# A change to a kernel

A Trainium2 kernel in raw Bass. Each change is traced through the code before it is run; then its result is given, and at the end why.

## The inputs

From the reference program:

~~~python
D_MODEL = 2048
BATCH = 1
SEQ = 512
DEPTH = 1
D_MIX = D_MODEL
HEAD_DIM = 64
RWKV_WIDTH = D_MIX // 2
FOX_WIDTH = D_MIX - RWKV_WIDTH
RWKV_HEADS = RWKV_WIDTH // HEAD_DIM
FOX_HEADS = FOX_WIDTH // HEAD_DIM
DECAY_LORA = max(32, int(round(1.8 * D_MODEL ** 0.5 / 32)) * 32)
ICLR_LORA = max(32, int(round(1.8 * D_MODEL ** 0.5 / 32)) * 32)
GATE_LORA = max(32, int(round(0.6 * D_MODEL ** 0.8 / 32)) * 32)
RWKV_COLS = 3 * RWKV_WIDTH + DECAY_LORA + ICLR_LORA + GATE_LORA
FOX_COLS = 3 * FOX_WIDTH + FOX_HEADS
N_IN = RWKV_COLS + FOX_COLS
D_FF = -(-(8 * D_MODEL) // (3 * 256)) * 256
PLE_DIM = 256
BLOCK_Q = 128
RMS_EPS = 1e-6
GN_EPS = 64e-5
kernel_name = "rwkv7_fox_hybrid_layer"
~~~

The reference program's inputs, by name, type and shape:

~~~text
x: float32 [1, 512, 2048]
p: float32 [1, 1, 512, 256]
attn_norm_g: float32 [1, 2048]
w_in: float32 [1, 2048, 6608]
shift_mu: float32 [1, 3520]
w0: float32 [1, 1024]
w2: float32 [1, 96, 1024]
a0: float32 [1, 1024]
a2: float32 [1, 96, 1024]
g2: float32 [1, 256, 1024]
k_k: float32 [1, 1024]
k_a: float32 [1, 1024]
r_k: float32 [1, 16, 64]
lnx_g: float32 [1, 1024]
lnx_b: float32 [1, 1024]
q_norm_g: float32 [1, 64]
k_norm_g: float32 [1, 64]
fgate_b: float32 [1, 16]
w_out: float32 [1, 2048, 2048]
ffn_norm_g: float32 [1, 2048]
w_gate: float32 [1, 2048, 5632]
w_up: float32 [1, 2048, 5632]
w_down: float32 [1, 5632, 2048]
ple_proj: float32 [1, 256, 2048]
ple_norm_g: float32 [1, 2048]
ple_gate_norm_g: float32 [1, 2048]
ple_gate_w: float32 [1, 2048, 2048]
ple_gate_b: float32 [1, 2048]
~~~

## The kernel

This version passes the check below. Parts that the changes do not touch are left out, as marked.

~~~python
import math
import concourse.bass as bass
from concourse import mybir
F32 = mybir.dt.float32
F32R = mybir.dt.float32r
BF16 = mybir.dt.bfloat16
U32 = mybir.dt.uint32
ALU = mybir.AluOpType
ACT = mybir.ActivationFunctionType
AX = mybir.AxisListType
P = 128
SEQ = 512
D_MODEL = 2048
KT = D_MODEL // P
HALF = KT // 2
# ... lines 16 to 20 left out
LORA_SLABS = 4
GROUP_SLABS = 12
# ... lines 23 to 31 left out
LATE_SLABS = LATE * OUT_SLABS // KT
# ... lines 33 to 37 left out
N_PROJ = N_FFN + CHUNKS * CHUNK_SLABS
PROJ_SLABS = 2
# ... lines 40 to 46 stand in the diff
NC = SEQ // CH
ROUND_AT, SUBTRACT_AT = ((0, 8), (0, 3)), ((0, 8), (2, 4))
ITEMS_START, ITEM_STEPS = 5, 5
TAIL_TILES = [*range(6), *range(8, 14), 6, 7, 14, 15]
# ... lines 51 to 65 stand in the diff
    PAR[_name] = (sum(w for _, w in PAR.values()), _width)
N_PAR = sum(w for _, w in PAR.values())
MU_K, MU_R, MU_V, K_K, K_A, R_K, W0, A0, LN_G, LN_B = range(10)
NG_PAR = 10
def after(eng, sem, value):
    if not (isinstance(value, int) and value <= 0):
        eng.wait_ge(sem, value)
def layer(nc, d):
    sems = {}
    def S(name):
        if name not in sems:
            sems[name] = nc.alloc_semaphore(name)
        return sems[name]
    scratch = {}
    def own_wait(eng, place=1):
# ... lines 81 to 83 left out
        elif eng.engine == mybir.EngineType.Pool:
            nc.gpsimd.tensor_tensor(t[:, place:place + 1], t[:, 0:1], t[:, 0:1], ALU.add)
        else:
            nc.scalar.activation(t[:, 1:2], t[:, 0:1], ACT.Copy)
    f32 = lambda name, shape: nc.dram_tensor(name, shape, F32)
    y_dram = f32("y_scratch", [KT, P, SEQ]).ap()
    c_dram = f32("c_scratch", [2, 16, SEQ]).ap()
# ... lines 91 to 99 stand in the diff
    raw = sb("raw", [P, 2, HALF * P])
    w_hi = sb("w_hi", [P, 4, HALF * P], F32R)
    w_lo = sb("w_lo", [P, 4, HALF * P], F32R)
# ... lines 103 to 112 left out
    at[0] = first
# ... lines 114 to 122 left out
    at[0] = first
# ... lines 124 to 128 left out
    at[0] = shared
# ... lines 130 to 135 left out
    rstd_h = sb("rstd_h", [P, SEQ])
    at[0] = shared
# ... lines 138 to 141 left out
    u_t = sb("u_t", [P, SEQ + 1])
    t1 = sb("t1", [P, SEQ])
    t2 = sb("t2", [P, SEQ])
# ... lines 145 to 156 left out
    at[0] = last_keys
    cf = sb("cf", [P, 2, SEQ])
    at[0] = overlay
    acc_x = sb("acc_x", [P, 2, SEQ])
    at[0] = overlay
# ... lines 162 to 166 left out
    at[0] = after_keys
# ... lines 168 to 171 left out
    at[0] = after_keys + 4 * 4 * NC * CH
# ... lines 173 to 175 left out
    at[0] = after_keys + 4 * 2 * NC * CH
# ... lines 177 to 181 left out
    at[0] = after_keys
    x_raw = sb("x_raw", [P, KT, SEQ])
    sqx = sb("sqx", [P, 4, SEQ])
    after_start = at[0]
    at[0] = after_probs
# ... lines 187 to 189 left out
    bonus = sb("bonus", [P, 2, SEQ])
# ... lines 191 to 197 left out
    g_par = sb("g_par", [P, 2, NG_PAR])
    st_scale = sb("st_scale", [P, 2, NC])
# ... lines 200 to 205 stand in the diff
        a, w = PAR[name]
        return par[:, a:a + w]
    def const(c, n=P):
        return consts[:, c:c + n]
# ... lines 210 to 214 left out
    raw_landed = [S("raw_landed_first_half"), S("raw_landed_second_half")]
    hi_ready, lo_ready, weights_used = S("hi_ready"), S("lo_ready"), S("weights_used")
    tile_evacuated = S("tile_evacuated")
    ring_slots = lambda n_par, half: 2 * n_par + half
    def load_slab(sp, n, src, cols=(HALF * P, HALF * P), start=0):
        for half in range(2):
            after(sp, lo_ready, 2 * n + half - 1)
            sp.dma_start(raw[:, half, 0:cols[half]], src[:, start + sum(cols[:half]):start + sum(cols[:half + 1])]
                         ).then_inc(raw_landed[half], 16)
    def round_slab(act, n, par2, cols=(HALF * P, HALF * P), halves=(0, 1)):
        for half in halves:
            act.wait_ge(raw_landed[half], 16 * (n + 1))
            after(act, weights_used, 2 * n + half - 3)
            nc.scalar.activation(w_hi[:, ring_slots(par2, half), 0:cols[half]], raw[:, half, 0:cols[half]],
                                 ACT.Copy).then_inc(hi_ready, 1)
    def subtract_slab(dve, n, par2, cols=(HALF * P, HALF * P), halves=(0, 1)):
        for half in halves:
            dve.wait_ge(hi_ready, 2 * n + half + 1)
            s = ring_slots(par2, half)
            nc.vector.tensor_tensor(w_lo[:, s, 0:cols[half]], raw[:, half, 0:cols[half]],
                                    w_hi[:, s, 0:cols[half]].bitcast(F32), ALU.subtract).then_inc(lo_ready, 1)
# ... lines 236 to 242 left out
    def multiply_slab(pe, n, par2, x_hi, x_lo, kts=(HALF, HALF), side=None, bank=None, input_ready=None, used=None):
# ... lines 244 to 246 left out
        kt = 0
        for half in range(2):
# ... lines 249 to 266 left out
    def both_heads(out, weights, moving, start, stop, done=None, cross=False):
        for h in range(2):
            ins = nc.tensor.matmul(out[hp(h + cross)], weights[hp(h)], moving[hp(h)], start=start, stop=stop,
# ... lines 270 to 275 stand in the diff
        if kind == 0 and kt == 8:
            if ft == 0:
# ... lines 278 to 280 left out
                if not (isinstance(g, int) and g == 0):
# ... lines 282 to 286 left out
            nc.tensor.matmul(aux[:], w2a2[0:LORA, 0, tok(ft)], tanh_w[0:LORA, :], start=True, stop=True
                             ).then_inc(S("z_done"), 1)
        if kind == 0 and kt == 10:
            pe.wait_ge(S("sigmoid_z_ready"), f + 1)
            nc.tensor.matmul(aux[:], w2a2[0:LORA, 1, tok(ft)], xa_t[0:LORA, :], start=True, stop=True
                             ).then_inc(S("a_done"), 1)
        if kind == 1 and kt == 5:
# ... lines 294 to 303 stand in the diff
        pe.wait_ge(S("v_mixed"), f + 1)
        pe.wait_ge(S("bonus_ready"), f + 1)
        yield
        for c in range(NC):
            both_heads(aux[:, chunk(c)], t2[:, chunk(c)], ident, True, True, S("v_turned") if c == NC - 1 else None)
    def pe_fox_values(pe, g, ft):
        pe.wait_ge(tile_evacuated, LORA_SLABS + GROUP_SLABS * g + GROUP_SLABS - 1 + ft)
        for tt in range(TT):
# ... lines 312 to 331 stand in the diff
    def pe_finish(pe, s, kt, gp):
        if s != 0:
            return
        if kt in (1, 2):
            ft = kt - 1
            pe.wait_ge(S("Y_ready"), NC * gp + NC)
            nc.tensor.matmul(mean_bank[ft][:], const(C_BLK), AR[:, ft, 1, :], start=True, stop=True
# ... lines 339 to 342 left out
        if kt in (4, 5):
# ... lines 344 to 347 left out
        if kt in (7, 9):
# ... lines 349 to 540 left out
    def act_rwkv_prep(act, s, kt, g):
        ft, kind = s // 3, s % 3
        f = 2 * g + ft
        gp_col = lambda c: g_par[:, ft, c:c + 1]
        if kind == 0 and kt == 8:
            act.wait_ge(S("z_done"), f + 1)
            act.wait_ge(S("g_par_landed"), 16 * (g + 1))
            nc.scalar.activation(sg_t[:], aux[:], ACT.Sigmoid, bias=gp_col(W0)).then_inc(S("sigmoid_z_ready"), 1)
        if kind == 0 and kt == 10:
            act.wait_ge(S("a_done"), f + 1)
            nc.scalar.activation(a_t[:], aux[:], ACT.Sigmoid, bias=gp_col(A0)).then_inc(S("a_ready"), 1)
# ... lines 552 to 561 left out
        if kind == 1 and kt == 1:
            act.wait_ge(S("k_mixed"), f + 1)
            nc.scalar.activation(t1[:], t2[:], ACT.Square, scale=gp_col(K_K)).then_inc(S("k_square_ready"), 1)
        if kind == 1 and kt == 6:
            act.wait_ge(S("k_sum_ready"), f + 1)
# ... lines 567 to 576 stand in the diff
    def act_values(act, g, ft):
        act.wait_ge(S("v_turned"), 2 * (2 * g + ft + 1))
        nc.scalar.activation(v_st[:, :, ft, :], aux[:].rearrange("p (t c) -> p t c", t=NC), ACT.Copy
                             ).then_inc(S("v_st_ready"), 1)
    def act_fox_values(act, gf, ft):
        act.wait_ge(S("fox_v_turned"), gf + 1)
# ... lines 583 to 598 stand in the diff
            act_fox_values(act, 2 * g, 0)
    def act_finish(act, s, kt, gp):
# ... lines 601 to 604 left out
        if kt in (2, 3):
# ... lines 606 to 638 left out
    def act_recurrence(act, s, kt, g):
        st = slot_of(s, kt)
        c, k = chain_step(st)
        if st in X_SLOTS:
            m = X_SLOTS.index(st)
            for half in range(2):
                act.wait_ge(S("X_done"), 2 * (4 * g + 2 * m + half + 1))
                nc.scalar.activation(X_t[:, half * NC:(half + 1) * NC, :], by_chunk(level_bank[half][:]), ACT.Copy
                                     ).then_inc(S("X_ready"), 1)
        if k == 0:
            act.wait_ge(S("R0_done"), 2 * (NC * g + c + 1))
            if c == 0:
                act.wait_ge(S("B_turned"), 2 * ((NC - 1) * g + 1))
            nc.scalar.activation(R0_t[:], by_chunk(b3[:, 0:2 * CH]), ACT.Copy).then_inc(S("R0_ready"), 1)
            if c == 0:
                act_turned_B(act, g, c)
                act_turned_K(act, g, c)
        if k == U_AT:
            act.wait_ge(S("U_done"), 2 * (NC * g + c + 1))
            nc.scalar.activation(U_t[:], by_chunk(b7[:, 0:2 * CH]), ACT.Copy).then_inc(S("U_ready"), 1)
            if c < NC - 2:
                act_turned_B(act, g, c + 1)
        if k == STATE_AT:
            act.wait_ge(S("Y_done"), 2 * (NC * g + c + 1))
            nc.scalar.activation(AR[:, :, 1, chunk(c)], by_chunk(y_bank[c % 2][:, 0:2 * CH]), ACT.Copy
                                 ).then_inc(S("Y_ready"), 1)
            if c < NC - 2:
                act_turned_K(act, g, c + 1)
    def act_turned_B(act, g, c):
        act.wait_ge(S("B_turned"), 2 * ((NC - 1) * g + c + 1))
        nc.scalar.activation(bk_tok[:, c % 2, 0], by_chunk(b3[:, 2 * CH:4 * CH]), ACT.Copy
                             ).then_inc(S("B_tok_ready"), 1)
    def act_turned_K(act, g, c):
        act.wait_ge(S("K_turned"), 2 * ((NC - 1) * g + c + 1))
        nc.scalar.activation(bk_tok[:, c % 2, 1], by_chunk(b7[:, 2 * CH:4 * CH]), ACT.Copy
                             ).then_inc(S("K_tok_ready"), 1)
# ... lines 675 to 686 stand in the diff
            dve.wait_ge(S("fox_v_turned"), 2 * g)
        evacuate(dve, n, psum[(s - 1) % 2]).then_inc(tile_evacuated, 1)
        if kind == 1:
# ... lines 690 to 697 stand in the diff
        if kind == 0:
            if ft == 1:
                dve.wait_ge(S("v_turned"), 2 * f)
            after(dve, S("bonus_v_ready"), f)
            nc.vector.scalar_tensor_tensor(out=t2[:], in0=t1[:], scalar=gp_col(MU_K), in1=u_t[:, 1:SEQ + 1],
                                           op0=ALU.mult, op1=ALU.add).then_inc(S("k_mixed"), 1)
        if kind == 1:
            if ft == 0 and not (isinstance(g, int) and g == 0):
                dve.wait_ge(S("y_rwkv_stored"), 32 * g)
            nc.vector.scalar_tensor_tensor(out=AR[:, ft, 1, :], in0=t1[:], scalar=gp_col(MU_R),
                                           in1=u_t[:, 1:SEQ + 1], op0=ALU.mult, op1=ALU.add
                                           ).then_inc(S("r_mixed"), 1)
            dve.wait_ge(S("r_mixed"), f + 1)
            nc.vector.scalar_tensor_tensor(out=t1[:], in0=AR[:, ft, 1, :], scalar=gp_col(R_K), in1=t2[:],
# ... lines 712 to 723 stand in the diff
        gp_col = lambda c: g_par[:, ft, c:c + 1]
        if kind == 0 and kt == 9:
            dve.wait_ge(S("sigmoid_z_ready"), f + 1)
            after(dve, S("R_ready"), f)
            for c in range(NC):
                ins = nc.vector.tensor_tensor_scan(d_t[:, chunk(c)], ones[:, 0:CH], sg_t[:, chunk(c)], 0.0, ALU.mult,
# ... lines 730 to 735 left out
            nc.vector.tensor_tensor(d3, d3, mid[:].unsqueeze(2).to_broadcast([P, NC, CH]), ALU.subtract
                                    ).then_inc(S("d_ready"), 1)
# ... lines 738 to 743 stand in the diff
        if kind == 1 and kt == 9:
            dve.wait_ge(S("k_rnorm_ready"), f + 1)
            dve.wait_ge(S("decays_ready"), f + 1)
            nc.vector.scalar_tensor_tensor(out=t1[:], in0=t2[:], scalar=gp_col(K_K), in1=t1[:],
                                           op0=ALU.mult, op1=ALU.mult).then_inc(S("key_step"), 1)
            dve.wait_ge(S("key_step"), 6 * f + 1)
            nc.vector.scalar_tensor_tensor(out=AR[:, ft, 0, :], in0=t1[:], scalar=-1.0, in1=sg_t[:],
                                           op0=ALU.mult, op1=ALU.mult).then_inc(S("key_step"), 1)
        if kind == 1 and kt == 10:
            dve.wait_ge(S("key_step"), 6 * f + 2)
            nc.vector.tensor_tensor(t1[:], t1[:], a_t[:], ALU.mult).then_inc(S("key_step"), 1)
            dve.wait_ge(S("key_step"), 6 * f + 3)
            nc.vector.tensor_tensor(B_t[:, ft, :], t1[:], pi_t[:], ALU.mult).then_inc(S("key_step"), 1)
# ... lines 757 to 762 left out
        if kind == 1 and kt == 12:
            dve.wait_ge(S("key_step"), 6 * f + 6)
            nc.vector.tensor_tensor(K_t[:, ft, :], t2[:], pi_t[:], ALU.mult).then_inc(S("K_ready"), 1)
    def dve_arrival_fox(dve, s, g):
        n = LORA_SLABS + GROUP_SLABS * g + s - 1
        c = s - 7
        if c >= 1:
            if c <= 4:
                dve.wait_ge(S("fox_qk_ready"), 4 * g + c)
# ... lines 772 to 780 stand in the diff
                ps = slice(HD * hh, HD * hh + HD)
                ins = nc.vector.scalar_tensor_tensor(out=dst[0:HD, 2 * (c % 2) + hh, :], in0=u_t[ps, 1:SEQ + 1],
                                                     scalar=gain[ps, :], in1=t2[ps, :], op0=ALU.mult, op1=ALU.mult)
# ... lines 784 to 787 left out
        if kt in (1, 2):
# ... lines 789 to 793 left out
        if kt in (7, 10):
# ... lines 795 to 804 left out
        if kt in (8, 11):
# ... lines 806 to 810 left out
    def dve_attention(dve, s, kt, gp):
# ... lines 812 to 822 left out
        if q is not None and q % (2 * TT) == 2 * TT - 1:
            j = q // TT
            dve.wait_ge(S("pv_done"), 4 * gp + j + 1)
# ... lines 826 to 832 stand in the diff
        st = slot_of(s, kt)
        if st == LN_SLOT:
            nc.vector.tensor_copy(ln_par[:], g_par[:, :, LN_G:LN_B + 1]).then_inc(S("ln_kept"), 1)
# ... lines 836 to 860 left out
        if last_step == SB - 2 + SB % 2:
            dve.wait_ge(S("solve_step"), 28 * g + 28)
            nc.vector.tensor_tensor(solved[:, 0], block_t[:], const(C_I16, SB * SB).rearrange("p (r c) -> p r c", c=SB),
                                    ALU.add).then_inc(S("blocks_solved"), 1)
# ... lines 865 to 893 left out
    def pool_rwkv_prep(pool, s, kt, g):
        if s % 3 == 0 and kt == 11:
            pool.wait_ge(S("d_ready"), 2 * g + s // 3 + 1)
            nc.gpsimd.tensor_tensor(sg_t[:], d_t[:], sg_t[:], ALU.subtract).then_inc(S("d_prev_ready"), 1)
    def pool_attention(pool, s, kt, gp):
        q = attention_item(s, kt, "scale")
        if q is not None:
# ... lines 901 to 903 left out
            nc.gpsimd.tensor_scalar(probs[:, q % 2, 0:n], probs[:, q % 2, 0:n], small[:, 12 + q % 2:13 + q % 2],
                                    1.0, ALU.mult, ALU.mult).then_inc(S("probs_normed"), 1)
# ... lines 906 to 915 left out
        half, p = divmod(c, NC // 2)
# ... lines 917 to 931 left out
    def dve_arrival_lora(dve, m):
# ... lines 933 to 938 left out
        evacuate(dve, m, lora_bank[m]).then_inc(tile_evacuated, 1)
        dve.wait_ge(S("shift_ready"), m + 1)
# ... lines 941 to 948 left out
        if m == 0:
# ... lines 950 to 954 left out
            nc.vector.scalar_tensor_tensor(out=cf[fs, 1, :], in0=cf[fs, 0, :], scalar=-1.0, in1=cf[fs, 0, :],
                                           op0=ALU.mult, op1=ALU.max).then_inc(S("forget_step"), 1)
            dve.wait_ge(S("forget_log_step"), 2)
            nc.vector.scalar_tensor_tensor(out=cf[fs, 1, :], in0=cf[fs, 0, :], scalar=0.0, in1=cf[fs, 1, :],
                                           op0=ALU.min, op1=ALU.subtract).then_inc(S("forget_step"), 1)
# ... lines 960 to 967 left out
            nc.vector.tensor_scalar(cf[fs, 1, :], cf[fs, 0, :], -1.0, None, ALU.mult).then_inc(S("c_ready"), 1)
    def act_arrival_lora(act, m):
        if m == 0:
            act.wait_ge(S("lora_mixed"), 1)
            nc.scalar.activation(tanh_w[0:LORA, :], t2[0:LORA, :], ACT.Tanh).then_inc(S("tanh_ready"), 1)
# ... lines 973 to 977 left out
        if m >= 2:
            act.wait_ge(S("lora_mixed"), m)
            nc.scalar.activation(sig_g[:, m - 2, :], t2[:], ACT.Sigmoid).then_inc(S("sig_g_ready"), 1)
    def pool_arrival_lora(pool, m):
        pool.wait_ge(tile_evacuated, m + 1)
        nc.gpsimd.tensor_tensor(t1[:], u_t[:, 0:SEQ], u_t[:, 1:SEQ + 1], ALU.subtract).then_inc(S("shift_ready"), 1)
    def hn_steps(gain):
# ... lines 985 to 996 left out
        def on_pool(pool, idx):
            pool.wait_ge(S("h_squared"), idx + 1)
            nc.gpsimd.tensor_tensor(acc_h[:], acc_h[:], sq_s[:], ALU.add).then_inc(S("h_summed"), 1)
# ... lines 1000 to 1025 left out
    slab_of = lambda g, s: LORA_SLABS + GROUP_SLABS * g + s
    ffn_base = lambda c: N_FFN + CHUNK_SLABS * c
    down_base = lambda c: N_FFN + CHUNK_SLABS * c + 2 * CF
    with nc.Block() as block:
        @block.sync
        def _(sp):
            sp.dma_start(par[:], d["params"]).then_inc(S("par_landed"), 16)
            x_quarter = lambda i: d["xT"][4 * i:4 * i + 4].rearrange("k p t -> p k t")
            for i in range(KT // 2):
                if i in (0, 2):
                    half = i // 2
                    sp.dma_start(raw[:, half, :], d["w_mix"][0][:, half * HALF * P:(half + 1) * HALF * P]
                                 ).then_inc(raw_landed[half], 16)
                sp.dma_start(x_raw[:, 2 * i:2 * i + 2, :], d["xT"][2 * i:2 * i + 2].rearrange("k p t -> p k t")
                             ).then_inc(S(f"x_landed_{i}"), 16)
            load_slab(sp, 1, d["w_mix"][1])
            sp.dma_start(ones[:], d["consts"][:, C_ONE:C_ONE + P]).then_inc(S("ones_landed"), 16)
            sp.dma_start(ccol[:], d["consts"][:, C_COL:C_COL + 8]).then_inc(S("ones_landed"), 16)
            sp.dma_start(consts[:], d["consts"]).then_inc(S("consts_landed"), 16)
            sp.dma_start(id16[:], d["id16"]).then_inc(S("consts_landed"), 16)
            def load_params(g):
                sp.dma_start(g_par[:], d["g_params"][g]).then_inc(S("g_par_landed"), 16)
            def load_lora(g):
                for i, w in enumerate(("w2", "a2")):
# ... lines 1050 to 1114 left out
            sp.wait_ge(tile_evacuated, N_OUT)
# ... lines 1116 to 1118 left out
            for i in range(4):
                sp.dma_start(h_t[:, 4 * i:4 * i + 4, :], x_quarter(i)).then_inc(S(f"x_landed_{i}"), 16)
# ... lines 1121 to 1143 left out
        def _(pe):
            for n in range(LORA_SLABS):
                def side(kt):
                    if n == 2 and kt == HALF:
                        pe.wait_ge(S("consts_landed"), 32)
# ... lines 1149 to 1174 left out
            for i in range(EARLY):
                for j in range(2):
                    tail(2 * i + j)
                    if i == 0:
                        pe.wait_ge(tile_evacuated, N_OUT - 1 + j)
# ... lines 1180 to 1197 left out
            for u in range(LATE_SLABS):
                n = N_LATE + u
                for r in range(LATE):
# ... lines 1201 to 1203 left out
                    if o < 2:
                        pe.wait_ge(tile_evacuated, N_LATE - 1 + o)
# ... lines 1206 to 1240 left out
            for u in range(PROJ_SLABS):
                for r in range(PROJ_TILES):
                    tile = N_PROJ + PROJ_TILES * u + r
                    pe.wait_ge(tile_evacuated, tile - 1)
# ... lines 1245 to 1250 left out
                if u == 0:
                    pe.wait_ge(S("h_summed"), 2 * KT + 2)
                    pe.wait_ge(S("norm_ready"), NORM_FFN)
                    nc.tensor.matmul(aux[:], ones[:], acc_h[:], start=True, stop=True).then_inc(S("norm_summed"), 1)
            def gate_slab(o, j, first):
                def side(kt):
                    if first and kt == 15:
                        pe.wait_ge(S("e_summed"), KT)
                        pe.wait_ge(S("norm_ready"), NORM_GATE)
# ... lines 1260 to 1270 left out
        def _(act):
            act.wait_ge(S("par_landed"), 16)
            nc.scalar.activation(scratch[mybir.EngineType.Activation][:, 0:2], par[:, 0:2], ACT.Copy)
            for kt in range(KT):
                if kt in (0, 6):
                    round_slab(act, 0, 0, halves=(kt // 6,))
                if kt == 12:
                    round_slab(act, 1, 1, halves=(0,))
                act.wait_ge(S(f"x_landed_{kt // 2}"), 16)
                nc.scalar.activation(in_hi[:, kt, :], x_raw[:, kt, :], ACT.Copy, scale=gain_of("attn_g")[:, kt:kt + 1]
                                     ).then_inc(S("in_hi_ready"), 1)
            round_slab(act, 1, 1, halves=(1,))
            for kt in range(KT):
                if kt in (8, 12):
                    round_slab(act, 2, 0, halves=(kt // 12,))
                if kt >= 4:
                    act.wait_ge(S("x_summed_dve" if kt % 2 == 0 else "x_summed_pool"), kt // 2 - 1)
                nc.scalar.activation(sqx[:, kt % 4, :], x_raw[:, kt, :], ACT.Square
                                     ).then_inc(S("x_squared_even" if kt % 2 == 0 else "x_squared_odd"), 1)
            def rstd(dst, norm):
                act.wait_ge(S("norm_summed"), norm)
                nc.scalar.activation(dst[:], aux[:], ACT.Ln, scale=1.0 / D_MODEL, bias=cb(CB_RMS)
                                     ).then_inc(S("norm_logged"), 1)
                act.wait_ge(S("norm_logged"), norm)
                nc.scalar.activation(dst[:], dst[:], ACT.Exp, scale=-0.5).then_inc(S("norm_ready"), 1)
            act.wait_ge(S("ones_landed"), 32)
            round_slab(act, 3, 1)
            rstd(rstd_x, NORM_X)
            act_arrival_lora(act, 0)
            round_slab(act, 4, 0)
            act_arrival_lora(act, 1)
            act_arrival_lora(act, 2)
            def group(g, gp):
                for s in range(GROUP_SLABS):
                    if s == 0 and gp is None:
                        act_arrival_lora(act, LORA_SLABS - 1)
                    for kt in range(KT):
                        if s < 6:
                            if gp is not None:
                                act_attention(act, s, kt, gp)
# ... lines 1311 to 1324 stand in the diff
                    act.wait_ge(S("o_ready"), 2 * (GROUPS - 1) + i - 13)
                if i == EARLY:
                    act.wait_ge(weights_used, 2 * N_OUT)
                nc.scalar.activation(in_hi[:, i, :], tail_source(i), ACT.Copy).then_inc(S("in_hi_ready"), 1)
            round_slab(act, N_OUT + 1, 1, halves=(0,))
# ... lines 1330 to 1358 left out
            def gate_up_pair(c, i, last):
                for j in range(2):
# ... lines 1361 to 1363 left out
                    if j == 0:
                        act.wait_ge(tile_evacuated, n + 1)
                        nc.scalar.activation(silu_s[:], gate_s[:], ACT.Silu).then_inc(S("silu_ready"), 1)
                    else:
                        act.wait_ge(S("act_product_ready"), t + 1)
                        nc.scalar.activation(act_hi[:, i, :], up_s[:], ACT.Copy).then_inc(S("act_hi_ready"), 1)
# ... lines 1370 to 1376 left out
            for k in range(2):
                nc.scalar.activation(p_hi[:, k, :], p_raw[:, k, :], ACT.Copy).then_inc(S("p_hi_ready"), 1)
# ... lines 1379 to 1381 left out
            pairs(act, CF, lambda i, last: gate_up_pair(CHUNKS - 1, i, last))
            pairs(act, OUT_SLABS // 2, lambda i, last: down_pair(CHUNKS - 1, i, last, True))
# ... lines 1384 to 1397 stand in the diff
                if isinstance(o, int) and o == 0:
                    rstd(rstd_e, NORM_E)
                act.wait_ge(tile_evacuated, TILE_GATE + o + 1)
# ... lines 1401 to 1410 left out
        def _(dve):
# ... lines 1412 to 1434 left out
            nc.vector.tensor_scalar(qg8[:], gain_of("q_g"), HD ** -0.5, None, ALU.mult).then_inc(S("q_gain_ready"), 1)
            dve.wait_ge(S("ones_landed"), 32)
            dve.wait_ge(S("consts_landed"), 32)
# ... lines 1438 to 1447 left out
            def group(g, gp):
                for s in range(GROUP_SLABS):
# ... lines 1450 to 1458 left out
                    for kt in range(KT):
                        if s < 6:
# ... lines 1461 to 1472 stand in the diff
                nc.vector.tensor_tensor(in_lo[:, i, :], tail_source(i), in_hi[:, i, :].bitcast(F32), ALU.subtract
                                        ).then_inc(S("in_ready"), 1)
            subtract_slab(dve, N_OUT + 1, 1, halves=(0,))
            for i in range(AHEAD):
                cut(i)
            dve_arrival_fox(dve, GROUP_SLABS, GROUPS - 1)
            def add_to_residual(o, n, j):
                dve.wait_ge(weights_used, 2 * n + 2)
                nc.vector.tensor_tensor(h_t[:, o, :], h_t[:, o, :], psum[j][:], ALU.add).then_inc(tile_evacuated, 1)
            for st in range(TAIL_SLOTS):
                m, kt = tail_slab_at(st)
                if kt == 0:
                    for o in ((0, 1) if m == 0 else (m + 1,)):
                        if o % 4 == 0:
                            dve.wait_ge(S(f"x_landed_{o // 4}"), 32)
# ... lines 1488 to 1500 left out
            for i in range((2 + TAIL_SLABS) // 4, 4):
                dve.wait_ge(S(f"x_landed_{i}"), 32)
# ... lines 1503 to 1529 left out
            def gate_up_pair(c, i, last):
                for j in range(2):
# ... lines 1532 to 1535 left out
                    if j == 0:
                        nc.vector.tensor_tensor(gate_s[:], psum[0][:], rstd_h[:], ALU.mult
                                                ).then_inc(tile_evacuated, 1)
                    else:
                        dve.wait_ge(S("low_part_ready"), 2 + t)
                        nc.vector.tensor_tensor(up_s[:], psum[1][:], rstd_h[:], ALU.mult
                                                ).then_inc(tile_evacuated, 1)
                        dve.wait_ge(tile_evacuated, n + 1)
# ... lines 1544 to 1567 left out
            for u in range(PROJ_SLABS):
                for r in range(PROJ_TILES):
                    t = PROJ_TILES * u + r
                    if r % 4 == 3:
                        dve.wait_ge(weights_used, 2 * (N_PROJ + u) + r // 4 + 1)
# ... lines 1573 to 1582 stand in the diff
                    subtract_slab(dve, n + 2, j)
                if isinstance(o, int) and o == 0:
                    dve.wait_ge(S("norm_ready"), NORM_GATE)
                    dve.wait_ge(S("norm_ready"), NORM_E)
                if not (isinstance(o, int) and o == 0):
                    dve.wait_ge(S("out_ready"), o)
                nc.vector.scalar_tensor_tensor(out=up_s[:], in0=e_t[:, o, :], scalar=gain_of("ple_g")[:, o_col(o)],
                                               in1=rstd_e[:], op0=ALU.mult, op1=ALU.mult).then_inc(S("e_ready"), 1)
                dve.wait_ge(weights_used, 2 * n + 2)
                nc.vector.tensor_tensor(gate_s[:], psum[j][:], rstd_h[:], ALU.mult
                                        ).then_inc(tile_evacuated, 1)
                dve.wait_ge(S("gate_ready"), o + 1)
                dve.wait_ge(S("e_ready"), o + 1)
                nc.vector.tensor_tensor(up_s[:], up_s[:], silu_s[:], ALU.mult).then_inc(S("gated"), 1)
                dve.wait_ge(S("gated"), o + 1)
                nc.vector.tensor_tensor(h_t[:, o, :], h_t[:, o, :], up_s[:], ALU.add).then_inc(S("out_ready"), 1)
# ... lines 1599 to 1606 left out
        def _(pool):
# ... lines 1608 to 1618 left out
            nc.gpsimd.memset(u_t[:, 0:1], 0.0).then_inc(S("u_column_cleared"), 1)
# ... lines 1620 to 1624 left out
            pool.wait_ge(S("consts_landed"), 32)
# ... lines 1626 to 1643 left out
            pool.wait_ge(S("o_stored"), 32 * (GROUPS - 1) + 1)
            for i in range(4):
# ... lines 1646 to 1652 stand in the diff
            pool.wait_ge(S("in_ready"), 2 * KT)
            nc.gpsimd.memset(acc_h[:], 0.0).then_inc(S("h_summed"), 1)
# ... lines 1655 to 1664 left out
            for o in range(KT):
                pool.wait_ge(S("e_squared"), o + 1)
                after(pool, S("e_summed"), o)
                nc.gpsimd.tensor_tensor(acc_e[:], acc_e[:], sq_e[:, o % 2, :], ALU.add).then_inc(S("e_summed"), 1)
# ... lines 1669 to 1677 left out
def kernel(x, p, attn_norm_g, w_in, shift_mu, w0, w2, a0, a2, g2, k_k, k_a, r_k, lnx_g, lnx_b, q_norm_g,
# ... lines 1679 to 1693 left out
        for ft in range(2):
            c = P * (2 * g + ft)
            parts += [wi[:, RW + c:RW + c + P], wi[:, c:c + P], wi[:, 2 * RW + c:2 * RW + c + P]]
        for kind in range(3):
# ... lines 1698 to 1702 left out
    w_mix = np.concatenate([tiles(np.concatenate(parts, 1)), w_out_tiles, w_late.reshape(LATE_SLABS, P, D_MODEL)])
# ... lines 1704 to 1739 left out
        "w_mix": w_mix, "w_gu": gu, "w_down": down, "ple_proj": proj, "ple_gate": tiles(A(ple_gate_w)),
# ... lines 1741 to 1753 left out
~~~

## The check

Each version is built for the chip and then run in the instruction-level simulator with its race detector on. The run must end, and the outputs must be finite and agree with the reference within bounds. A version can fail by a data race, a semaphore race, a deadlock, NaN or inf, wrong values, a read of memory that it has not written, or a refusal by the build. The simulator fills memory that was never written with NaN and refuses most reads of bytes that still belong to an earlier tile.

## Change 1, to the kernel above

~~~diff
--- before.py
+++ after.py
@@ -40,7 +40,7 @@
 PROJ_TILES = 8
 N_GATE = N_PROJ + PROJ_SLABS
 TILE_GATE = N_PROJ + PROJ_SLABS * PROJ_TILES
-GATE_CUT_AT = (5, 8, 12, 15)
+GATE_CUT_AT = (5, 8, 13)
 CH = 64
 SB = 16
 LEVELS = 2
@@ -51,15 +51,19 @@
 PARTS = {"scores": 0, "exp": 1, "scale": 2, "turn": 10, "values": 12}
 GRAM_SLOTS = (1, 3, 5, 7)
 SOLVE_SLOT, SOLVE_RATE = 19, 2
-X_SLOTS, D_SLOTS = (42, 47), (44, 49)
-CHAIN_SLOT, CHAIN_STEP = 52, 5
+X_SLOTS, D_SLOTS = (43, 48), (45, 50)
+CHAIN_SLOT, CHAIN_STEP = 53, 5
+MIX_AT = 9
 U_AT, STATE_AT = 2, 3
+BONUS_AT = 11
+FOX_SUM_AT, FOX_LN_AT, FOX_EXP_AT, FOX_QK_AT = (8, 6, 6, 5), (9, 7, 8, 7), (9, 7, 10, 9), (10, 8, 11, 10)
 NORM_X, NORM_FFN, NORM_GATE, NORM_E = 1, 2, 3, 4
 DECAY = math.exp(-0.5)
 RMS_EPS, GN_EPS = 1e-6, 64e-5
 C_ID, C_ONE, C_BLK, C_I64, C_MASK, C_LEVEL = 0, P, 2 * P, 3 * P, 3 * P + CH, 3 * P + 3 * CH
 C_I16 = C_LEVEL + 2 * LEVELS * CH
 C_COL = C_I16 + SB * SB
+SIZES = {"low": (SEQ,), "high": (SEQ,), "high_pair": (2, SEQ)}
 PAR = {}
 for _name, _width in (("attn_g", 16), ("ffn_g", 16), ("gate_g", 16), ("ple_g", 16), ("gate_b", 16),
                       ("mu", 4), ("f_bias", 1), ("q_g", 1), ("k_g", 1)):
@@ -91,9 +95,13 @@
     blocks_dram = f32("blocks_scratch", [P // SB, SB, SB, SB]).ap()
     solved_dram = f32("solved_scratch", [P // SB, 2, SB, SB, SB]).ap()
     at = [(nc.sbuf_base + 63) // 64 * 64]
+    home = {}
+    def rounded(name, of):
+        return nc.alloc_sbuf_tensor_at(f"{name}_of_{of}", [P, *SIZES[name]], F32R, offset=home[of])
     def sb(name, shape, dt=F32):
         size = math.prod(shape[1:]) * (2 if dt == BF16 else 4)
         t = nc.alloc_sbuf_tensor_at(name, shape, dt, offset=at[0])
+        home[name] = at[0]
         at[0] += (size + 31) // 32 * 32
         assert at[0] <= nc.sbuf_usable_end, (name, at[0], nc.sbuf_usable_end)
         return t
@@ -200,6 +208,9 @@
     ln_par = sb("ln_par", [P, 2, 2])
     mid = sb("mid", [P, NC])
     small = sb("small", [P, 64])
+    blocks_r = sb("blocks_r", [P, P], F32R)
+    t1_low, t2_high = rounded("low", "t1"), rounded("high", "t2")
+    bonus_high = rounded("high_pair", "bonus")
     psum = [nc.alloc_psum_tensor(f"bank{i}", [P, SEQ], F32) for i in range(8)]
     aux, b3, b4, b5, b6, b7 = psum[2:]
     def gain_of(name):
@@ -270,6 +281,9 @@
                                    skip_group_check=True)
             if done is not None:
                 ins.then_inc(done, 1)
+    def pe_block_sum(high, low):
+        nc.tensor.matmul(aux[:], blocks_r[:], high, start=True, stop=False)
+        return nc.tensor.matmul(aux[:], blocks_r[:], low, start=False, stop=True)
     def pe_rwkv_prep(pe, s, kt, g):
         ft, kind = s // 3, s % 3
         f = 2 * g + ft
@@ -294,10 +308,12 @@
             pe.wait_ge(S("k_square_ready"), f + 1)
             pe.wait_ge(S("a_ready"), f + 1)
             nc.tensor.matmul(aux[:], const(C_BLK), t1[:], start=True, stop=True).then_inc(S("k_sum_done"), 1)
-        if kind == 2 and kt == 4:
-            pe.wait_ge(S("rk_ready"), f + 1)
+        if kind == 2 and kt == BONUS_AT:
+            if isinstance(g, int) and f == 0:
+                pe.wait_ge(S("blocks_rounded"), 1)
+            pe.wait_ge(S("rk_low_ready"), f + 1)
             pe.wait_ge(S("k_sum_ready"), f + 1)
-            nc.tensor.matmul(aux[:], const(C_BLK), t1[:], start=True, stop=True).then_inc(S("bonus_done"), 1)
+            pe_block_sum(bonus_high[:, ft, :], t1_low[:]).then_inc(S("bonus_done"), 1)
         if s == 3 and kt == 4:
             yield from pe_values(pe, 2 * g)
     def pe_values(pe, f):
@@ -312,20 +328,17 @@
             last = nc.tensor.transpose(aux[:, tok(tt)], u_t[:, 1 + tt * P:1 + (tt + 1) * P], const(C_ID))
         last.then_inc(S("fox_v_turned"), 1)
     def pe_fox_prep(pe, s, kt, g):
-        if kt != 4 or s < 6:
-            return
-        if s == 6:
+        if s == 6 and kt == MIX_AT + 4:
             yield from pe_values(pe, 2 * g + 1)
-            return
         c = s - 7
-        if c < 4:
-            pe.wait_ge(S("fox_square_ready"), 4 * g + c + 1)
+        if 0 <= c < 4 and kt == FOX_SUM_AT[c]:
+            pe.wait_ge(S("fox_square_low_ready"), 4 * g + c + 1)
             if c == 0:
                 pe.wait_ge(S("v_st_ready"), 2 * g + 2)
             else:
                 pe.wait_ge(S("fox_rstd_ready"), 4 * g + c)
-            nc.tensor.matmul(aux[:], const(C_BLK), t1[:], start=True, stop=True).then_inc(S("fox_sum_done"), 1)
-        else:
+            pe_block_sum(t2_high[:], t1_low[:]).then_inc(S("fox_sum_done"), 1)
+        if c == 4 and kt == 4:
             pe.wait_ge(S("fox_rstd_ready"), 4 * g + 4)
             pe_fox_values(pe, g, 0)
     mean_bank, var_bank, gate_bank = (b5, b6), (b7, b5), (b6, b7)
@@ -567,10 +580,13 @@
             nc.scalar.activation(t1[:], t1[:], ACT.Ln, scale=2.0 ** 16).then_inc(S("k_log_ready"), 1)
             act.wait_ge(S("k_log_ready"), f + 1)
             nc.scalar.activation(t1[:], t1[:], ACT.Exp, scale=-0.5, bias=cb(CB_KK)).then_inc(S("k_rnorm_ready"), 1)
-        if kind == 2 and kt == 5:
-            act.wait_ge(S("bonus_done"), f + 1)
+        if kind == 2 and kt == BONUS_AT - 6:
+            act.wait_ge(S("rk_ready"), f + 1)
             if not (isinstance(g, int) and g == 0):
                 act.wait_ge(S("y_plus_bonus"), 2 * g)
+            nc.scalar.activation(bonus_high[:, ft, :], t1[:], ACT.Copy).then_inc(S("rk_high_ready"), 1)
+        if kind == 2 and kt == BONUS_AT + 1:
+            act.wait_ge(S("bonus_done"), f + 1)
             nc.scalar.activation(bonus[:, ft, :], aux[:], ACT.Copy).then_inc(S("bonus_ready"), 1)
         if s == 3 and kt == 5:
             act_values(act, g, 0)
@@ -583,16 +599,19 @@
         nc.scalar.activation(fv_tok[:, :, tok(ft)], aux[:].rearrange("p (t c) -> p t c", t=TT), ACT.Copy
                              ).then_inc(S("fox_v_tok_ready"), 1)
     def act_fox_prep(act, s, kt, g):
-        if s == 6 and kt == 5:
+        if s == 6 and kt == MIX_AT + 5:
             act_values(act, g, 1)
         c = s - 7
         if 0 <= c < 4 and kt == 2:
             act.wait_ge(tile_evacuated, LORA_SLABS + GROUP_SLABS * g + s)
             nc.scalar.activation(t1[:], u_t[:, 1:SEQ + 1], ACT.Square).then_inc(S("fox_square_ready"), 1)
-        if 0 <= c < 4 and kt == 5:
+            act.wait_ge(S("fox_square_ready"), 4 * g + c + 1)
+            nc.scalar.activation(t2_high[:], t1[:], ACT.Copy).then_inc(S("fox_square_high_ready"), 1)
+        if 0 <= c < 4 and kt == FOX_LN_AT[c]:
             act.wait_ge(S("fox_sum_done"), 4 * g + c + 1)
             nc.scalar.activation(t2[:], aux[:], ACT.Ln, scale=1.0 / HD, bias=cb(CB_RMS)
                                  ).then_inc(S("fox_log_ready"), 1)
+        if 0 <= c < 4 and kt == FOX_EXP_AT[c]:
             act.wait_ge(S("fox_log_ready"), 4 * g + c + 1)
             nc.scalar.activation(t2[:], t2[:], ACT.Exp, scale=-0.5).then_inc(S("fox_rstd_ready"), 1)
         if c == 4 and kt == 5:
@@ -675,12 +694,13 @@
     def evacuate(dve, n, bank):
         dve.wait_ge(weights_used, 2 * n + 2)
         return nc.vector.tensor_tensor(u_t[:, 1:SEQ + 1], bank[:], rstd_x[:], ALU.mult)
+    def dve_shift(dve, n):
+        dve.wait_ge(tile_evacuated, n + 1)
+        nc.vector.tensor_tensor(t1[:], u_t[:, 0:SEQ], u_t[:, 1:SEQ + 1], ALU.subtract).then_inc(S("shift_ready"), 1)
     def dve_arrival_rwkv(dve, s, g):
         n = LORA_SLABS + GROUP_SLABS * g + s - 1
         ft, kind = (s - 1) // 3, (s - 1) % 3
         f = 2 * g + ft
-        a = 6 * g + s - 1
-        gp_col = lambda c: g_par[:, ft, c:c + 1]
         if s == 1 and isinstance(g, int) and g == 0:
             dve.wait_ge(S("lora_mixed"), LORA_SLABS - 1)
         if s == 1 and not (isinstance(g, int) and g == 0):
@@ -690,8 +710,13 @@
             dve.wait_ge(S("K_ready"), f + 1)
         if kind == 2:
             dve.wait_ge(S("bonus_done"), f + 1)
-        dve.wait_ge(tile_evacuated, n + 1)
-        nc.vector.tensor_tensor(t1[:], u_t[:, 0:SEQ], u_t[:, 1:SEQ + 1], ALU.subtract).then_inc(S("shift_ready"), 1)
+        if s < 6:
+            dve_shift(dve, n)
+    def dve_mix_rwkv(dve, s, g):
+        ft, kind = (s - 1) // 3, (s - 1) % 3
+        f = 2 * g + ft
+        a = 6 * g + s - 1
+        gp_col = lambda c: g_par[:, ft, c:c + 1]
         if s == 1:
             dve.wait_ge(S("g_par_landed"), 16 * (g + 1))
         dve.wait_ge(S("shift_ready"), LORA_SLABS + a + 1)
@@ -712,12 +737,19 @@
                                            op0=ALU.mult, op1=ALU.mult).then_inc(S("rk_ready"), 1)
             dve.wait_ge(S("rk_ready"), f + 1)
             nc.vector.tensor_tensor(AR[:, ft, 1, :], AR[:, ft, 1, :], d_t[:], ALU.mult).then_inc(S("R_ready"), 1)
-        if kind == 2:
-            nc.vector.scalar_tensor_tensor(out=t2[:], in0=t1[:], scalar=gp_col(MU_V), in1=u_t[:, 1:SEQ + 1],
-                                           op0=ALU.mult, op1=ALU.add).then_inc(S("v_mixed"), 1)
-            dve.wait_ge(S("v_mixed"), f + 1)
-            dve.wait_ge(S("bonus_ready"), f + 1)
-            nc.vector.tensor_tensor(bonus[:, ft, :], bonus[:, ft, :], t2[:], ALU.mult).then_inc(S("bonus_v_ready"), 1)
+        if kind == 2 and ft == 0:
+            dve_mix_values(dve, g, 0)
+    def dve_mix_values(dve, g, ft):
+        f = 2 * g + ft
+        if ft == 1:
+            dve.wait_ge(S("shift_ready"), LORA_SLABS + 3 * f + 3)
+        nc.vector.scalar_tensor_tensor(out=t2[:], in0=t1[:], scalar=g_par[:, ft, MU_V:MU_V + 1],
+                                       in1=u_t[:, 1:SEQ + 1], op0=ALU.mult, op1=ALU.add).then_inc(S("v_mixed"), 1)
+        dve.wait_ge(S("v_mixed"), f + 1)
+        dve.wait_ge(S("bonus_ready"), f + 1)
+        nc.vector.tensor_tensor(bonus[:, ft, :], bonus[:, ft, :], t2[:], ALU.mult).then_inc(S("bonus_v_ready"), 1)
+    def low_part(high):
+        return nc.vector.tensor_tensor(t1_low[:], t1[:], high.bitcast(F32), ALU.subtract)
     def dve_rwkv_prep(dve, s, kt, g):
         ft, kind = s // 3, s % 3
         f = 2 * g + ft
@@ -738,6 +770,9 @@
             dve.wait_ge(S("d_ready"), f + 1)
             nc.vector.tensor_tensor(small[:, 0:NC - 1], d3[:, 0:NC - 1, CH - 1], mid[:, 1:NC], ALU.add
                                     ).then_inc(S("st_exponent_ready"), 1)
+        if kind == 2 and kt == BONUS_AT - 5:
+            dve.wait_ge(S("rk_high_ready"), f + 1)
+            low_part(bonus_high[:, ft, :]).then_inc(S("rk_low_ready"), 1)
         if kind == 1 and kt == 5:
             dve.wait_ge(S("k_sum_done"), f + 1)
             nc.vector.tensor_scalar(t1[:], aux[:], 1e-24, None, ALU.max).then_inc(S("k_sum_ready"), 1)
@@ -772,9 +807,17 @@
         if c == 5:
             dve.wait_ge(S("fox_v_turned"), 2 * g + 1)
         evacuate(dve, n, psum[(s - 1) % 2]).then_inc(tile_evacuated, 1)
+    def dve_fox_low(dve, s, kt, g):
+        c = s - 7
+        if 0 <= c < 4 and kt == 3:
+            dve.wait_ge(S("fox_square_high_ready"), 4 * g + c + 1)
+            low_part(t2_high[:]).then_inc(S("fox_square_low_ready"), 1)
     def dve_fox_prep(dve, s, kt, g):
+        if s == 6 and kt == MIX_AT:
+            dve_shift(dve, LORA_SLABS + GROUP_SLABS * g + 5)
+            dve_mix_values(dve, g, 1)
         c = s - 7
-        if 0 <= c < 4 and kt == 6:
+        if 0 <= c < 4 and kt == FOX_QK_AT[c]:
             dve.wait_ge(S("fox_rstd_ready"), 4 * g + c + 1)
             dst, gain = (q_aug, qg8) if c < 2 else (k_aug, gain_of("k_g"))
             for hh in range(2):
@@ -826,7 +869,7 @@
             if j == 1:
                 dve.wait_ge(S("o_stored"), 32 * gp + 1)
             nc.vector.tensor_copy(o_t[:, j // 2, :], b7[:]).then_inc(S("o_ready"), 1)
-    LN_SLOT = 9
+    LN_SLOT = 13
     def level_mask(m, lower):
         return repeated(C_LEVEL + (2 * m + lower) * CH, CH, NC).bitcast(U32)
     def dve_recurrence(dve, s, kt, g):
@@ -1311,14 +1354,14 @@
                                 act_finish(act, s, kt, gp)
                             act_rwkv_prep(act, s, kt, g)
                         else:
+                            act_recurrence(act, s, kt, g)
                             act_fox_prep(act, s, kt, g)
-                            act_recurrence(act, s, kt, g)
                         if kt in ROUND_AT[s < 6]:
                             round_slab(act, slab_of(g, s) + 1, (s + 1) % 2, halves=(ROUND_AT[s < 6].index(kt),))
             group_loop(act, group)
             def cut(i):
                 if i < EARLY:
-                    act.wait_ge(S(f"y_landed_{i // 3}"), 16)
+                    act.wait_ge(S(f"x_landed_{4 + i // 3}"), 32)
                 elif i < 14:
                     act.wait_ge(S("y_rwkv_ready"), 2 * GROUPS)
                 else:
@@ -1384,14 +1427,15 @@
             for u in range(PROJ_SLABS):
                 for r in range(PROJ_TILES):
                     t = PROJ_TILES * u + r
+                    if t in GATE_CUT_AT:
+                        k = GATE_CUT_AT.index(t)
+                        round_slab(act, N_GATE + k // 2, k // 2, halves=(k % 2,))
+                    if t == PROJ_TILES + 1:
+                        rstd(rstd_h, NORM_GATE)
                     act.wait_ge(tile_evacuated, N_PROJ + t + 1)
                     after(act, S("e_summed"), t - 1)
                     nc.scalar.activation(sq_e[:, t % 2, :], e_t[:, t, :], ACT.Square).then_inc(S("e_squared"), 1)
-                    if t in GATE_CUT_AT:
-                        k = GATE_CUT_AT.index(t)
-                        round_slab(act, N_GATE + k // 2, k // 2, halves=(k % 2,))
-                    if t == PROJ_TILES:
-                        rstd(rstd_h, NORM_GATE)
+            round_slab(act, N_GATE + 1, 1, halves=(1,))
             def gate_slot(o, j, last):
                 if not last:
                     round_slab(act, N_GATE + o + 2, j)
@@ -1461,12 +1505,15 @@
                             if gp is not None:
                                 dve_attention(dve, s, kt, gp)
                                 dve_finish(dve, s, kt, gp)
+                            if s > 0 and kt == 0:
+                                dve_mix_rwkv(dve, s, g)
                             dve_rwkv_prep(dve, s, kt, g)
                             cut_next_slab(s, kt, g)
                         else:
+                            dve_fox_low(dve, s, kt, g)
+                            dve_recurrence(dve, s, kt, g)
                             cut_next_slab(s, kt, g)
                             dve_fox_prep(dve, s, kt, g)
-                            dve_recurrence(dve, s, kt, g)
             group_loop(dve, group)
             def cut(i):
                 dve.wait_ge(S("in_hi_ready"), KT + i + 1)
@@ -1573,10 +1620,10 @@
                     else:
                         dve.wait_ge(S("proj_done"), 3 * (t // 4) + t % 4 + 1)
                     nc.vector.tensor_copy(e_t[:, t, :], psum[(N_PROJ + t) % 2][:]).then_inc(tile_evacuated, 1)
-                    if t - 1 in GATE_CUT_AT:
-                        k = GATE_CUT_AT.index(t - 1)
+                    if t - 2 in GATE_CUT_AT[:2]:
+                        k = GATE_CUT_AT.index(t - 2)
                         subtract_slab(dve, N_GATE + k // 2, k // 2, halves=(k % 2,))
-            subtract_slab(dve, N_GATE + 1, 1, halves=(1,))
+            subtract_slab(dve, N_GATE + 1, 1)
             def gate_slot(o, j, last):
                 n = N_GATE + o
                 if not last:
@@ -1646,7 +1693,7 @@
                 pool.wait_ge(S("x_used"), 4 * (GROUPS - 1) + i + 1)
                 pool.dma_start(in_lo[:, 3 * i:3 * i + 3, :].bitcast(F32),
                                y_dram[y_at(3 * i):y_at(3 * i) + 3].rearrange("k p t -> p k t")
-                               ).then_inc(S(f"y_landed_{i}"), 16)
+                               ).then_inc(S(f"x_landed_{4 + i}"), 16)
             for s in range(6):
                 for kt in range(KT):
                     pool_attention(pool, s, kt, GROUPS - 1)
~~~

### Trace

1. The hunks in order.
- Constants: `GATE_CUT_AT` has three entries. `X_SLOTS`, `D_SLOTS` and `CHAIN_SLOT` move by one. `MIX_AT`, `BONUS_AT`, `FOX_*_AT` and `SIZES` are new.
- Allocator: `home` records offsets, and `rounded` makes F32R aliases.
- New tensors: `blocks_r` `[P, P]` F32R, and the aliases `t1_low`, `t2_high`, `bonus_high`.
- PE: `pe_block_sum` does two matmuls into `aux` (bank 2). The bonus sum moves to s kind 2, kt 11, and waits on `blocks_rounded` and `rk_low_ready`. The Fox sums use `fox_square_low_ready`, and the values of ft 1 go to kt 13.
- ACT: adds the high copies into `bonus_high` and `t2_high`, and moves the bonus evacuation to kt 12.
- DVE: splits arrival into shift and mix, adds `low_part`, and delays the ft 1 value mix to s 6, kt 9. `LN_SLOT` becomes 13.
- ACT and DVE call order inside s >= 6 changes.
- `y_landed_i` becomes `x_landed_{4+i}` with a wait of 32.
- The gate cuts and `rstd_h` move, on ACT and DVE.

2. Names in the allocator. `rounded("low", "t1")` reads `home["t1"]`, and `sb("t1", [P, SEQ])` has run before it. `t2` and `bonus` are also made by `sb` earlier. Shapes are [P,512], [P,512] and [P,2,512], matching their homes: 2048, 2048 and 4096 bytes. `blocks_r` adds 512 bytes per partition. The total cannot be formed, since many allocations are left out.

3. Operands of `pe_block_sum`. Stationary `blocks_r[:]` is F32R [128,128]; moving `high` and `low` are F32R [128,512]; the output is one bank of 512 fp32. The first has `start=True, stop=False` and the second `start=False, stop=True`, in order on PE, so the pair accumulates as intended. Dtypes match. Nothing illegal shows here.

4. Who writes `blocks_r`? In the diff the name stands in `blocks_r = sb("blocks_r", [P, P], F32R)` and in the two matmuls of `pe_block_sum`. No activation, tensor operation, memset or DMA names it as a destination. The lines left out are the same before and after, and before the change the name `blocks_r` did not exist, so no left-out line could write it under that name. `rounded` makes no alias of it either, because the three calls name `t1`, `t2` and `bonus`. The 0/1 block matrix never reaches those bytes.

5. Who increments `blocks_rounded`? The PE line is `if isinstance(g, int) and f == 0: pe.wait_ge(S("blocks_rounded"), 1)`. `S` allocates the semaphore on first use and it starts at 0. The diff holds no `.then_inc(S("blocks_rounded"), ...)`, and no printed line does. A left-out increment would have to exist already in the passing code, for a rounding of a tensor that did not exist there.

6. Is the wait reached? `gp is None` in the ACT group and the tests `isinstance(g, int) and g == 0` elsewhere point to a first group called with g = 0. With s = 2, `ft, kind = 0, 2` and f = 0; at kt = 11 `kind == 2 and kt == BONUS_AT` holds. PE then waits for 1 on a semaphore standing at 0.

7. Do earlier points in group 0 stop the kernel first? At s = 1, kt = 0 the DVE evacuates, calls `dve_shift`, then `dve_mix_rwkv` with kind 0: `k_mixed` reaches 1, after the shift wait of LORA_SLABS + 1 = 5. At s = 2 kind is 1: `r_mixed`, then `rk_ready` = 1 and `R_ready` = 1. ACT at kt = 5 waits `rk_ready` >= 1, skips `y_plus_bonus` for g = 0, writes `bonus_high[:, 0, :]` and gives `rk_high_ready` = 1. DVE at kt = 6 waits for it and writes `t1_low` in place over `t1`, giving `rk_low_ready` = 1. These form no cycle. The in-place write has `rk_high_ready` behind it, which orders ACT's read of `t1`, and an elementwise update at equal offsets reads each element before replacing it.

8. After the PE stop. ACT at kt = 12 waits `bonus_done` >= 1, which only the second matmul of `pe_block_sum` increments. DVE at s = 3 with kind 2 waits `bonus_done` >= f + 1 = 1. PE, stuck ahead of that matmul, also issues none of the later slab multiplies, so `weights_used` stops, then `lo_ready`, then the slab loads on SP. Every engine with remaining work ends up waiting.

9. The renamed landing semaphores. `x_landed_4` to `x_landed_7` receive 16 each from the first loads, where `i` runs to 7; the h loads touch only 0 to 3. ACT consumes the first 16 by `act.wait_ge(S(f"x_landed_{kt // 2}"), 16)` long before Pool issues the y loads. The later 16 makes 32, and the wait of 32 needs both transfers whole. Balanced.

10. The gate cuts. t = 5 and 8 round slab N_GATE halves 0 and 1, t = 13 rounds half 0 of N_GATE + 1, and half 1 follows the loop. DVE subtracts at t = 7 and 10, then both halves of N_GATE + 1. At each subtract, `hi_ready` needs only a rounding that ACT does at t = 5 or 8, before it waits for evacuation t + 1. No cycle there.

11. The Fox path. For c = 0: square at kt 2 into `t1`, high copy into `t2_high`, DVE low part at kt 3 behind `fox_square_high_ready`, PE sum at kt 8, Ln at 9, Exp at 9, and qk at 10. Ln overwrites `t2` only after `fox_sum_done`, which follows both matmuls. That order closes. It is never reached in a run halted at s = 2.

12. Weighing. The certain fault is the PE wait for `blocks_rounded` at group 0, s = 2, kt = 11, with no increment anywhere on show. The unwritten `blocks_r` would be a read of uninitialised memory, but it stands behind that wait on the same queue, so the hang comes first on every schedule. The space total remains open, with small growth. The forecast is a hang.

Verdict before the run: it deadlocks (chance of passing: 4 in 100).

### Result

The version deadlocked.

~~~text
DeadlockException: Deadlock detected!
simulate(): machine quiescent with 8 timeline(s) still parked — deadlock:
  The program has branches, so an instruction said to be still to come may never run.
  Core 0: PE is stuck at I-1214 (EventSemaphore, just before kernel.py:285): blocks_rounded (Sem155) is 0 and must be >= 1. Nothing found on this core adds to it.
  Core 0: SP is stuck at I-190 (DMACopy, kernel.py:233): lo_ready (Sem103) is 16 and must be >= 17. DVE I-7824 (TensorTensor, kernel.py:245) would add 1, but comes 6 instructions after I-7814, where DVE is stuck; 119 more instructions would add to it.
  Core 0: ACT is stuck at I-5937 (Activation, kernel.py:590): bonus_done (Sem158) is 0 and must be >= 1. PE I-1216 (Matmult, kernel.py:286) would add 1, but comes 2 instructions after I-1214, where PE is stuck; 3 more instructions would add to it.
  Core 0: PL is stuck at I-9915 (TensorTensor, kernel.py:940): d_ready (Sem213) is 1 and must be >= 2. DVE I-7840 (TensorTensor, kernel.py:768) would add 1, but comes 18 instructions after I-7814, where DVE is stuck; 2 more instructions would add to it.
  Core 0: DVE is stuck at I-7814 (TensorTensor, kernel.py:696): weights_used (Sem104) is 13 and must be >= 14. PE I-1231 (Matmult, kernel.py:253) would add 1, but comes 17 instructions after I-1214, where PE is stuck; 101 more instructions would add to it.
~~~

## Trying a fix

Steps 4 to 6 found this: PE I-1214 waits for `blocks_rounded` (Sem155), which is 0 and must be >= 1. A repair must both write `blocks_r` with rounded C_BLK and signal it. ACT, after NORM_X, already follows the constants' loads in the order SP issues them.

~~~diff
--- before.py
+++ after.py
@@ -1340,4 +1340,6 @@
             round_slab(act, 3, 1)
             rstd(rstd_x, NORM_X)
+            act.wait_ge(S("consts_landed"), 32)
+            nc.scalar.activation(blocks_r[:], const(C_BLK), ACT.Copy).then_inc(S("blocks_rounded"), 1)
             act_arrival_lora(act, 0)
             round_slab(act, 4, 0)
~~~

The copy fills all 128 columns of `blocks_r` and gives the one increment that PE needs. `consts_landed` reaches 32 from two loads that SP issues ahead of slab 3, which ACT has already rounded, so no cycle arises. The 0 and 1 pattern should survive rounding if C_BLK holds it. Risks are an overlap of `blocks_r` in left-out allocations, and a fault in the bonus, Fox or gate order that the hang hid. A pass is likely. Chance of passing: 84 in 100.

The patched version stopped with an error in the simulator.

~~~text
RuntimeError: Attempt to update semaphore #113 x_landed_4 in software dma but it must start at 0 and instead its value is 16
~~~

### A second try, on top of the first

The first fault is gone from the message, and another that it hid now shows. `x_landed_4` (#113) stands at 16 when a software DMA first updates it, and such a semaphore must start at 0. SP's early load gave the 16: its loop runs `i` to 7, so names 4 to 7 are all used. Pool's y load then adds to `x_landed_{4 + i}`, the name that change 1 put in place of `y_landed_{i}`. Step 9 counted the total of 32 but not who issues each part. A repair can give Pool's loads a semaphore of their own, at all four indices. One name taking four increments of 16 costs fewer semaphores than four names. As loads in flight together fill one count out of order, ACT must wait for the whole 64.

~~~diff
--- before.py
+++ after.py
@@ -1364,5 +1364,5 @@
             def cut(i):
                 if i < EARLY:
-                    act.wait_ge(S(f"x_landed_{4 + i // 3}"), 32)
+                    act.wait_ge(S("y_landed"), 64)
                 elif i < 14:
                     act.wait_ge(S("y_rwkv_ready"), 2 * GROUPS)
@@ -1696,5 +1696,5 @@
                 pool.dma_start(in_lo[:, 3 * i:3 * i + 3, :].bitcast(F32),
                                y_dram[y_at(3 * i):y_at(3 * i) + 3].rearrange("k p t -> p k t")
-                               ).then_inc(S(f"x_landed_{4 + i}"), 16)
+                               ).then_inc(S("y_landed"), 16)
             for s in range(6):
                 for kt in range(KT):
~~~

`y_landed` starts at 0, and only Pool's four loads add to it, 64 in all. ACT now waits for every load before its first tail cut. Pool issues all four ahead of its last attention work, so no cycle is likely, though the increments of `x_used` are left out. The semaphore total grows by one, and the old reuse may have been meant to save some. A later fault in the gate order may also remain. Chance of passing: 77 in 100.

The patched version passed the check.

The patched version passed, though it was not run on a chip. The patch cures the second fault but adds more order than needed: ACT waits for all 64 before its first cut, giving up waits per load and the shared names. Restoring `y_landed_{i}` with waits of 16 would take three more semaphores. Step 9 does name Pool as the issuer of the y loads; what it missed is that the semaphore must stand at 0 when they first update it.

## Why change 1 failed

Two rules decide the case.

A wait needs an increment that can reach its value, and an input of a plain matmul needs a writer. The code and the first message show this. Before the change the block sums read `const(C_BLK)`, which a DMA fills and PE's wait on `consts_landed` covers, so neither a rounded copy nor its signal was needed. Removing only the new wait would have left the matmul reading unwritten bytes (not run).

A semaphore that a software DMA updates must stand at 0 at the first such update. The second message shows this, and the Trainium skill's page "DMA: Bandwidth & Descriptors" asks for a dedicated semaphore that is 0 at first DMA use. Before the change Pool's y loads had names that SP's loads did not touch. A correct total does not help, because the rule concerns the value at the start.

A chip would hang too at the first fault: the skill page on hangs names unsatisfiable semaphore waits as a cause.

The trace in hindsight. Steps 4 to 6 decided it: no writer of `blocks_r`, no increment of `blocks_rounded`, and the wait reached at f = 0. Steps 4 and 5 argue about left-out lines from the name being new in this change; the message confirms this for the increment.

Step 8 is false in where DVE stops: "DVE at s = 3 with kind 2 waits `bonus_done` >= f + 1 = 1". In the code `evacuate` comes before that wait, so DVE parks first on `weights_used`, 13 against 14, and never reaches it.

Step 9 ends with "Balanced". Its total of 32 is right, but the second message refuses the reuse: Pool's software DMA finds the semaphore at 16 where it must start at 0.

Step 10 is false for the subtract after the loop: its two halves need the roundings that ACT does at t = 13 and after its own loop, not those at t = 5 or 8.

The unwritten `blocks_r` is mended in the patched version. That version's pass bears out that the gate cuts and the Fox path of steps 10 and 11 close.

To carry over. When a change adds both a buffer and a semaphore for its readiness, find the instruction that writes the buffer and the increment that meets the first wait. If either name appears only on the reading side, follow the first group's trip to that wait. When a change merges two semaphores, check which queue issues each DMA and the value at the first update by a software DMA, not only the final count.
